# A change to a kernel

A Trainium2 kernel in Tile. Each change is traced through the code before it is run; then its result is given, and at the end why.

## The inputs

From the reference program:

~~~python
D_MODEL = 1024
BATCH = 1
SEQ = 2048
DEPTH = 1
PLE_DIM = 256
EPS = 1e-6
GM_WIDTH = 512
GM_GROUPS = 8
GM_CHUNK = 128
HG_HEADS = 4
HG_KEY = 128
HG_VAL = 128
HG_CHUNK = 64
HG_KW = HG_HEADS * HG_KEY
HG_VW = HG_HEADS * HG_VAL
IN_SPLITS = [GM_WIDTH, GM_WIDTH, HG_KW, HG_KW, HG_VW, HG_VW, D_MODEL, D_MODEL]
IN_COLS = sum(IN_SPLITS)
N_GROUPS = 4
EXP_PER_GROUP = 8
N_EXPERTS = N_GROUPS * EXP_PER_GROUP
TOP_K = 2
D_EXPERT = 512
MOE_BLOCK = 128
kernel_name = "hybrid_gmlp_hgrn2_hmoe_block"
_drawn_inputs = setup_inputs
def setup_inputs(seed: int = 0) -> dict:
    key = jax.random.key(seed)
    ks = jax.random.split(key, 24)
    def nrm(k, shape, scale):
        return jax.random.normal(k, shape, jnp.float32) * scale
    def gain(k, shape):
        return 1.0 + 0.05 * jax.random.normal(k, shape, jnp.float32)
    L = DEPTH
    return {
        "x": nrm(ks[0], (BATCH, SEQ, D_MODEL), 1.0),
        "p": nrm(ks[1], (DEPTH, BATCH, SEQ, PLE_DIM), 1.0),
        "g_mix": gain(ks[2], (L, D_MODEL)),
        "w_in": nrm(ks[3], (L, D_MODEL, IN_COLS), D_MODEL ** -0.5),
        "gm_ln_g": gain(ks[4], (L, GM_WIDTH)),
        "gm_ln_b": nrm(ks[5], (L, GM_WIDTH), 0.02),
        "gm_w_sp": nrm(ks[6], (L, GM_GROUPS, GM_CHUNK, GM_CHUNK), 0.1 * GM_CHUNK ** -0.5),
        "gm_b_sp": gain(ks[7], (L, GM_GROUPS, GM_CHUNK)),
        "w_up_a": nrm(ks[8], (L, GM_WIDTH, D_MODEL), GM_WIDTH ** -0.5),
        "hg_lb_param": gain(ks[9], (L + 1, HG_KW)),
        "hg_norm_g": gain(ks[10], (L, HG_VW)),
        "w_up_b": nrm(ks[11], (L, HG_VW, D_MODEL), HG_VW ** -0.5),
        "w_out": nrm(ks[12], (L, D_MODEL, D_MODEL), D_MODEL ** -0.5),
        "g_ffn": gain(ks[13], (L, D_MODEL)),
        "w_grp": nrm(ks[14], (L, D_MODEL, N_GROUPS), D_MODEL ** -0.5),
        "w_exp": nrm(ks[15], (L, D_MODEL, N_EXPERTS), D_MODEL ** -0.5),
        "w1": nrm(ks[16], (L, N_EXPERTS, D_MODEL, D_EXPERT), D_MODEL ** -0.5),
        "w3": nrm(ks[17], (L, N_EXPERTS, D_MODEL, D_EXPERT), D_MODEL ** -0.5),
        "w2": nrm(ks[18], (L, N_EXPERTS, D_EXPERT, D_MODEL), D_EXPERT ** -0.5),
        "g_ple": gain(ks[19], (L, D_MODEL)),
        "w_pg": nrm(ks[20], (L, D_MODEL, D_MODEL), D_MODEL ** -0.5),
        "w_ple": nrm(ks[21], (L, PLE_DIM, D_MODEL), PLE_DIM ** -0.5),
        "g_final": gain(ks[22], (D_MODEL,)),
    }
def setup_inputs(seed=0):
    import zlib
    import numpy as np
    out = dict(_drawn_inputs(seed))
    spreads = {}
    factors = {'gm_ln_g': 26.176, 'gm_ln_b': 42.9, 'hg_lb_param': 21.832, 'g_ple': 6.708}
    for name, (base, spread) in spreads.items():
        noise = np.random.default_rng([zlib.crc32(name.encode()), seed]).standard_normal(out[name].shape)
        drawn = base * np.exp(spread * noise) if base else spread * noise
        out[name] = __import__('jax').numpy.asarray(drawn.astype(out[name].dtype))
    for name, factor in factors.items():
        out[name] = (out[name] * factor).astype(out[name].dtype)
    return out
~~~

## The kernel

This version passes the check below. Parts that the changes do not touch are left out, as marked.

~~~python
from contextlib import ExitStack
import concourse.bass as bass
import concourse.tile as tile
from concourse import mybir
from concourse._compat import with_exitstack
from concourse.masks import make_identity
F32 = mybir.dt.float32
F32R = mybir.dt.float32r
BF16 = mybir.dt.bfloat16
I32 = mybir.dt.int32
U32 = mybir.dt.uint32
U8 = mybir.dt.uint8
AF = mybir.ActivationFunctionType
OP = mybir.AluOpType
AX = mybir.AxisListType
SYNC = mybir.DependencyInfo(mybir.DependencyClass.Sync, mybir.DependencyReason.DATA)
NOSYNC = mybir.DependencyInfo(mybir.DependencyClass.NoSync, mybir.DependencyReason.DATA)
PSUM = bass.MemoryType.PSUM
DRAM = bass.MemoryType.DRAM
T = 2048
D = 1024
KT = D // 128
NT = T // 128
TB = 512
NB = T // TB
MB = TB // 128
GW = 512
HW = 512
NH = 4
PLE = 256
NG = 4
EPG = 8
NE = 32
DE = 512
EPS = 1e-6
BIG = 1e30
GB = 7
RB = 3
UB = 40
MLB = 4
MID1 = 2
MID2 = 2
FILL = (-1, 4, -1, -1, -1, -1, -1, -1, -1, -1, -1, 2, -1, 1, -1)
def bcast_rows(ap, n, parts=128):
    return bass.AP(tensor=ap.tensor, offset=ap.offset, ap=[[0, parts], [1, n]])
def token_rows(vec, tv, pgrp):
    vec.tensor_single_scalar(tv, tv, 1, op=OP.arith_shift_right)
    vec.tensor_scalar(tv, tv, 4.0, pgrp, op0=OP.mult, op1=OP.add)
@with_exitstack
def tile_hybrid_block(ctx: ExitStack, tc: tile.TileContext, a, out):
    nc = tc.nc
    vec, act, pool, pe = nc.vector, nc.scalar, nc.gpsimd, nc.tensor
    x = a["x"][0]
    p_in = a["p"][0, 0]
    w_in = a["w_in"][0]
    out_r = out[0]
    const = ctx.enter_context(tc.tile_pool(name="const", bufs=1))
    dram = ctx.enter_context(tc.tile_pool(name="dram", bufs=1, space=DRAM))
    h2_d = dram.tile([T * 4, D // 4], F32, name="h2_d")
    tab_d = dram.tile([NE * T, 1], I32, name="tab_d")
    y_d = dram.tile([2 * T, D], F32, name="y_d")
    ple_d = [dram.tile([128, D], F32, name=f"ple_d{m}") for m in range(NT)]
    x1_d = [dram.tile([128, D], F32, name=f"x1_d{m}") for m in range(NT)]
    ps_a = ctx.enter_context(tc.tile_pool(name="ps_a", bufs=4, space=PSUM))
    ps_b = ctx.enter_context(tc.tile_pool(name="ps_b", bufs=4, space=PSUM))
    def mm():
        return ps_a.tile([128, 512], F32, name="pa")
    def px():
        return ps_b.tile([128, 512], F32, name="pb")
    ident = const.tile([128, 128], F32, name="ident")
    make_identity(nc, ident)
    eps = const.tile([128, 1], F32, name="eps")
    vec.memset(eps, EPS)
    gate = const.tile([128, NT, 2], F32, name="gate")
    counts = const.tile([1, NE], I32, name="counts")
    pgrp = const.tile([128, 1], F32, name="pgrp")
    plowf = const.tile([128, 1], F32, name="plowf")
    junk = const.tile([128, 512], BF16, name="junk")
    def after(ins, first):
        tc.add_manual_dep(ins.ins, first.ins.name, NOSYNC, reason="order on one engine")
    def rsqrt(y, v, tmp):
        vec.tensor_scalar(y.bitcast(I32), v.bitcast(I32), -0.5, 1597463007.0, op0=OP.mult, op1=OP.add)
        for _ in range(3):
            vec.tensor_tensor(tmp, y, y, op=OP.mult)
            vec.scalar_tensor_tensor(tmp, tmp, -0.5, v, op0=OP.mult, op1=OP.mult)
            vec.scalar_tensor_tensor(y, tmp, 1.5, y, op0=OP.add, op1=OP.mult)
    def rms_scale(ss, n, pl):
        rs = pl.tile([128, n], F32, name="rs")
        tmp = pl.tile([128, n], F32, name="tmp")
        tot = pl.tile([128, n], F32, name="tot")
        vec.tensor_tensor(tot, ss[:, :, 0], ss[:, :, 1], op=OP.add)
        vec.tensor_scalar(tot, tot, 1.0 / D, EPS, op0=OP.mult, op1=OP.add)
        rsqrt(rs, tot, tmp)
        return rs
    with ExitStack() as fin, ExitStack() as route_ctx, ExitStack() as moe_ctx:
        mix_ctx = ExitStack()
        mr = route_ctx.enter_context(tc.tile_pool(name="mr", bufs=1))
        rt = route_ctx.enter_context(tc.tile_pool(name="rt", bufs=1))
        sm = route_ctx.enter_context(tc.tile_pool(name="sm", bufs=2))
        wx = route_ctx.enter_context(tc.tile_pool(name="wx", bufs=8))
        gran = mix_ctx.enter_context(tc.tile_pool(name="gran", bufs=GB, side="right"))
        wraw = mix_ctx.enter_context(tc.tile_pool(name="wraw", bufs=RB, side="right"))
        hp = mix_ctx.enter_context(tc.tile_pool(name="hp", bufs=1, side="right"))
        mc = mix_ctx.enter_context(tc.tile_pool(name="mc", bufs=1, side="right"))
        wk = mix_ctx.enter_context(tc.tile_pool(name="wk", bufs=UB, side="right"))
        def u(name, dt=F32):
            return wk.tile([128, TB], dt, name=name, tag="u")
        def mcols(name, src, n):
            t = mc.tile([128, n], F32, name=name)
            nc.sync.dma_start(t, src.rearrange("(n p) -> p n", p=128))
            return t
        def wgran(src, n2, n3):
            raw = wraw.tile([128, n2, n3], F32, name="wraw", tag="wraw")
            nc.sync.dma_start(raw, src)
            hi = gran.tile([128, n2, n3], F32R, name="whi", tag="whi")
            lo = gran.tile([128, n2, n3], F32R, name="wlo", tag="wlo")
            act.activation(hi, raw, AF.Copy)
            vec.tensor_tensor(lo, raw, hi.bitcast(F32), op=OP.subtract)
            return hi, lo
        def split(src):
            hi = u("hi", F32R)
            act.activation(hi, src, AF.Copy)
            lo = u("lo", F32R)
            vec.tensor_tensor(lo, src, hi.bitcast(F32), op=OP.subtract)
            return hi, lo
        def fm(w, c0, xs):
            n_k = w.shape[0] // 128
            wv = w.rearrange("(h k p) c -> h p k c", p=128, k=4)
            ps = mm()
            for kh in range(n_k // 4):
                hi, lo = wgran(wv[kh][:, :, c0:c0 + 128], 4, 128)
                for k4 in range(4):
                    k = 4 * kh + k4
                    xhi, xlo = xs[k]
                    pe.matmul(ps, hi[:, k4], xhi, start=k == 0, stop=False)
                    pe.matmul(ps, hi[:, k4], xlo, start=False, stop=False)
                    pe.matmul(ps, lo[:, k4], xhi, start=False, stop=k == n_k - 1)
            return ps
        def tm(w, c0, xs):
            n_k = w.shape[0] // 128
            wv = w.rearrange("(h k p) c -> h p k c", p=128, k=2)
            ps = [mm() for _ in range(2)]
            for kh in range(n_k // 2):
                hi, lo = wgran(wv[kh][:, :, c0:c0 + 256], 2, 256)
                for k2 in range(2):
                    k = 2 * kh + k2
                    xhi, xlo = xs[k]
                    for m in range(MB):
                        o = ps[m // 2][:, (m % 2) * 256:(m % 2) * 256 + 256]
                        s = slice(m * 128, m * 128 + 128)
                        st = k == 0 and m % 2 == 0
                        pe.matmul(o, xhi[:, s], hi[:, k2], start=st, stop=False, skip_group_check=True)
                        pe.matmul(o, xhi[:, s], lo[:, k2], start=False, stop=False, skip_group_check=True)
                        pe.matmul(o, xlo[:, s], hi[:, k2], start=False, stop=k == n_k - 1, skip_group_check=True)
            return ps
        mc.tile([128, 1024], F32, name="gap")
        gmix = mcols("gmix", a["g_mix"][0], KT)
        C = {}
        def setup_hgrn():
            C["hng"] = mcols("hng", a["hg_norm_g"][0], NH)
            lbp = [mcols(f"lbp{i}", a["hg_lb_param"][i], NH) for i in range(2)]
            lbm = mc.tile([128, NH], F32, name="lbm")
            vec.tensor_tensor(lbm, lbp[0], lbp[1], op=OP.max)
            for i in range(2):
                vec.tensor_tensor(lbp[i], lbp[i], lbm, op=OP.subtract)
                act.activation(lbp[i], lbp[i], AF.Exp)
            vec.tensor_tensor(lbm, lbp[0], lbp[1], op=OP.add)
            vec.reciprocal(lbm, lbm)
            C["lb"] = lb = mc.tile([128, NH], F32, name="lb")
            vec.tensor_tensor(lb, lbp[0], lbm, op=OP.mult)
            C["oml"] = oml = mc.tile([128, NH], F32, name="oml")
            vec.tensor_scalar(oml, lb, -1.0, 1.0, op0=OP.mult, op1=OP.add)
            C["moml"] = moml = mc.tile([128, NH], F32, name="moml")
            vec.tensor_scalar(moml, oml, -1.0, None, op0=OP.mult)
            C["ones"] = ones = mc.tile([128, 128], F32, name="ones")
            vec.memset(ones, 1.0 / 128.0)
            C["cmask"] = cmask = mc.tile([128, TB], F32, name="cmask")
# ... lines 178 to 184 left out
            C["amask"] = amask = mc.tile([128, 4, 128], U8, name="amask")
            vec.tensor_copy(amask, af)
            C["attm"] = [mc.tile([128, 4, 128], F32, name=f"attm{i}") for i in range(2)]
            C["qz"] = [mc.tile([128, 4, 2, 128], F32, name=f"qz{i}") for i in range(2)]
# ... lines 189 to 191 left out
            C["S0"] = [[mc.tile([128, 128], F32, name=f"S0_{h}_{i}") for i in range(2)] for h in range(NH)]
            for h in range(NH):
                vec.memset(C["S0"][h][0], 0.0)
        def setup_gmlp():
            C["lng"] = mcols("lng", a["gm_ln_g"][0], 4)
            C["wspT"] = wspT = mc.tile([128, 8, 128], F32, name="wspT")
# ... lines 198 to 206 left out
            C["gmB"] = gmB = mc.tile([128, 4, 128], F32, name="gmB")
# ... lines 208 to 222 left out
        def setup_route():
            C["gffn"] = gffn = mr.tile([128, D], F32, name="gffn")
            pool.dma_start(gffn, bcast_rows(a["g_ffn"][0], D))
            C["wr"] = wr = mr.tile([128, KT, 100], F32R, name="wr")
            vec.memset(wr.bitcast(F32), 0.0)
            wrf = u("wrf")[:, :KT * 36].rearrange("p (k c) -> p k c", c=36)
            for w, c0, c1 in ((a["w_grp"][0], 0, NG), (a["w_exp"][0], NG, NG + NE)):
                wv = w.rearrange("(h r P j) c -> r P h j c", h=2, r=4, P=4)
                for r in range(4):
# ... lines 232 to 236 left out
            C["iota32"] = iota32 = mr.tile([128, NE], F32, name="iota32")
            pool.iota(iota32, pattern=[[1, NE]], base=0, channel_multiplier=0, allow_small_or_imprecise_dtypes=True)
            C["wt4"] = wt4 = mr.tile([128, MB, NG], F32, name="wt4")
            pool.iota(wt4, pattern=[[0, MB], [-1, NG]], base=NG, channel_multiplier=0,
                      allow_small_or_imprecise_dtypes=True)
            C["tokval"] = tokval = mr.tile([128, NT, 2], I32, name="tokval")
            pool.iota(tokval, pattern=[[256, NT], [1, 2]], base=0, channel_multiplier=2)
            C["before"] = before = mr.tile([128, 128], BF16, name="before")
# ... lines 245 to 247 left out
            C["onesb"] = onesb = mr.tile([128, 128], BF16, name="onesb")
            vec.memset(onesb, 1.0)
            C["acc"] = acc = mr.tile([128, NE], BF16, name="acc")
            vec.memset(acc, 0.0)
            pidx = sm.tile([128, 1], I32, name="pidx")
            plow = sm.tile([128, 1], I32, name="plow")
# ... lines 254 to 259 left out
            tiv = tini.rearrange("p (c f) -> p c f", f=128)
            pool.iota(tini, pattern=[[0, NE * 4], [32, 4]], base=2 * T, channel_multiplier=0)
            vec.tensor_scalar(tini, tini, plowf, None, op0=OP.add)
            pool.dma_start(tab_d.rearrange("(c p f) o -> p c (f o)", p=128, f=128), tiv)
        def load_x(b):
            xs = []
            ss = sm.tile([128, MB, 2], F32, name="ss")
            for m in range(MB):
                r0 = b * TB + m * 128
                hs = []
                for c in range(2):
                    xt = wx.tile([128, TB], F32, name="xt", tag="xt")
                    nc.sync.dma_start(xt, x[r0:r0 + 128, 512 * c:512 * c + 512])
                    act.activation(junk, xt, AF.Square, accum_out=ss[:, m, c:c + 1])
                    hs.append(xt)
                xs.append(hs)
            rs = rms_scale(ss, MB, sm)
            for c in range(2):
                for m in range(MB):
                    vec.tensor_scalar(xs[m][c], xs[m][c], rs[:, m:m + 1], None, op0=OP.mult)
            return xs
        def build_h(xs):
            h = []
            for k in range(KT):
# ... lines 284 to 287 left out
                hi = hp.tile([128, TB], F32R, name=f"hhi{k}")
                lo = hp.tile([128, TB], F32R, name=f"hlo{k}")
                act.activation(hi, pt, AF.Copy, scale=gmix[:, k:k + 1])
                vec.scalar_tensor_tensor(lo, pt, gmix[:, k:k + 1], hi.bitcast(F32), op0=OP.mult, op1=OP.subtract)
                h.append((hi, lo))
            return h
        def head(b, h, it, h_t):
# ... lines 295 to 345 left out
            for c in range(8):
                dst = sg[c // 4][:, c % 4] if c < 7 else C["S0"][h][(b + 1) % 2]
                vec.scalar_tensor_tensor(dst, Ss[c], eb[:, c * 64 + 63:c * 64 + 64], pd[c % 2][:, c // 2],
                                         op0=OP.mult, op1=OP.add)
                Ss.append(dst)
            po = px()
            for m in range(MB):
# ... lines 353 to 366 left out
        def gmlp(h_t):
# ... lines 368 to 374 left out
            for f in range(4):
                ps = fm(w_in, 128 * f, h_t)
                t = u("ut")
                act.activation(t, ps, AF.Gelu_apprx_tanh)
                ut.append(t)
            mv = sm.tile([128, MB, 2], F32, name="mv")
            for m in range(MB):
                st = sm.tile([128, 6], F32, name="st")
                vec.bn_stats(st, vt[m])
                vec.bn_aggr(mv[:, m], st)
            vr = sm.tile([128, MB], F32, name="vr")
            vy = sm.tile([128, MB], F32, name="vy")
            vtmp = sm.tile([128, MB], F32, name="vtmp")
            vec.tensor_scalar(vr, mv[:, :, 1], EPS, None, op0=OP.add)
            rsqrt(vy, vr, vtmp)
            for m in range(MB):
                vec.tensor_scalar(vt[m], vt[m], mv[:, m, 0:1], vy[:, m:m + 1], op0=OP.subtract, op1=OP.mult)
            ya = []
            for j in range(4):
# ... lines 394 to 404 left out
                vec.tensor_tensor(t1, t1, ut[j], op=OP.mult)
                ya.append(split(t1))
            return ya
        def gated(w_up, gate0, j, h_t, y):
            ps = fm(w_in, gate0 + 128 * j, h_t)
            s = u("sgate")
            act.activation(s, ps, AF.Sigmoid)
            ps = fm(w_up, 128 * j, y)
            vec.tensor_tensor(s, ps, s, op=OP.mult)
            return s
        scat = []
        def load_x1(b):
            x1 = []
            for m in range(MB):
                r0 = b * TB + m * 128
                hs = []
                for c in range(2):
                    xr = wx.tile([128, TB], F32, name="x1l", tag="xt") if b + 1 == NB else u("x1")
                    nc.sync.dma_start(xr, x[r0:r0 + 128, 512 * c:512 * c + 512])
                    hs.append(xr)
                x1.append(hs)
            return x1
        def out_proj(b, mg, x1):
            ss = sm.tile([128, MB, 2], F32, name="ss1")
# ... lines 429 to 442 left out
        def router(b, x1, ss, new, new_h):
            rs = rms_scale(ss, MB, sm)
            h2 = []
            for m in range(MB):
# ... lines 447 to 455 left out
                for c in range(2):
                    pool.dma_start(h2_d[mt * 512:(mt + 1) * 512].rearrange("(t P) c -> t P c", P=4)[:, 2 * c:2 * c + 2],
                                      hx[c].rearrange("p (P f) -> p P f", P=2))
                h2.append(hx)
            yield
            pl = mm()
            def logits(k, hi, lo):
                if k == 0:
                    pe.matmul(pl[:100], C["wr"][:, k], hi, start=True, stop=False)
                pe.matmul(pl[:36], C["wr"][:, k, 0:36], lo, start=False, stop=False)
                if k:
                    pe.matmul(pl[:100], C["wr"][:, k], hi, start=False, stop=k == KT - 1)
            parts = []
            for k in range(KT):
# ... lines 470 to 475 left out
                vec.tensor_tensor(lo, pt, hi.bitcast(F32), op=OP.subtract)
                parts.append((k, hi, lo))
                if k:
                    logits(*parts[k - 1])
# ... lines 480 to 488 left out
        def route(b, pt):
            L = rt.tile([128, MB, 36], F32, name="L")
# ... lines 491 to 493 left out
            gm = rt.tile([128, MB], F32, name="gm")
            vec.tensor_reduce(gm, gl, axis=AX.X, op=OP.max)
            gmb = gm[:, :, None].to_broadcast([128, MB, NG])
            ge = rt.tile([128, MB, NG], F32, name="ge")
            vec.tensor_tensor(ge, gl, gmb, op=OP.subtract)
            act.activation(ge, ge, AF.Exp)
            pg = rt.tile([128, MB], F32, name="pg")
            vec.tensor_reduce(pg, ge, axis=AX.X, op=OP.add)
            vec.reciprocal(pg, pg)
            gq = rt.tile([128, MB, NG], F32, name="gq")
            vec.tensor_tensor(gq, gl, gmb, op=OP.is_equal)
            vec.tensor_tensor(gq, gq, C["wt4"], op=OP.mult)
            gw = rt.tile([128, MB], F32, name="gw")
            vec.tensor_reduce(gw, gq, axis=AX.X, op=OP.max)
            vec.tensor_tensor(gq, C["wt4"], gw[:, :, None].to_broadcast([128, MB, NG]), op=OP.is_equal)
            vec.tensor_scalar(gq, gq, -1.0, BIG, op0=OP.add, op1=OP.mult)
            ep = rt.tile([128, MB, NE], F32, name="ep")
            vec.tensor_tensor(ep.rearrange("p m (g e) -> p m g e", g=NG),
                              L[:, :, NG:].rearrange("p m (g e) -> p m g e", g=NG),
                              gq[:, :, :, None].to_broadcast([128, MB, NG, EPG]), op=OP.add)
            m8 = rt.tile([128, MB, 8], F32, name="m8")
            i8 = rt.tile([128, MB, 8], U32, name="i8")
# ... lines 516 to 518 left out
            ed = rt.tile([128, MB], F32, name="ed")
            vec.tensor_tensor(ed, m8[:, :, 1], m8[:, :, 0], op=OP.subtract)
            act.activation(ed, ed, AF.Exp)
            er = rt.tile([128, MB], F32, name="er")
            vec.tensor_scalar(er, ed, 1.0, None, op0=OP.add)
            vec.reciprocal(er, er)
            gs = slice(b * MB, (b + 1) * MB)
# ... lines 526 to 528 left out
            ef = rt.tile([128, MB, 2], F32, name="ef")
            vec.tensor_copy(ef, i8[:, :, 0:2])
            oh = rt.tile([128, MB, 2, NE], F32, name="oh")
            for j in range(2):
                vec.tensor_tensor(oh[:, :, j], C["iota32"][:, None, :].to_broadcast([128, MB, NE]),
                                  ef[:, :, j:j + 1].to_broadcast([128, MB, NE]), op=OP.is_equal)
            ab = rt.tile([128, MB, NE], BF16, name="ab")
            vec.tensor_tensor(ab, oh[:, :, 0], oh[:, :, 1], op=OP.add)
            yield
            pr = px().rearrange("p (m c) -> p m c", m=MB)
            for m in range(MB):
                pe.matmul(pr[:, m, 0:NE], C["before"], ab[:, m], start=True, stop=False)
                for mm in range(m):
                    pe.matmul(pr[:, m, 0:NE], C["onesb"], ab[:, mm], start=False, stop=False)
                pe.matmul(pr[:, m, 0:NE], C["onesb"], C["acc"], start=False, stop=True)
            rk = rt.tile([128, MB, 2], F32, name="rk")
            for j in range(2):
                vec.tensor_tensor(oh[:, :, j], pr[:, :, 0:NE], oh[:, :, j], op=OP.mult)
                vec.tensor_reduce(rk[:, :, j], oh[:, :, j], axis=AX.X, op=OP.add)
            for m in range(MB):
                vec.tensor_tensor(C["acc"], C["acc"], ab[:, m], op=OP.add)
            ri = rt.tile([128, MB, 2], I32, name="ri")
            vec.tensor_copy(ri, rk)
            r7 = rt.tile([128, MB, 2], I32, name="r7")
            vec.tensor_single_scalar(r7, ri, 7, op=OP.arith_shift_right)
            r31 = rt.tile([128, MB, 2], I32, name="r31")
            vec.tensor_single_scalar(r31, ri, 31, op=OP.bitwise_and)
            r5 = rt.tile([128, MB, 2], I32, name="r5")
# ... lines 557 to 559 left out
            ad = rt.tile([128, MB, 2], I32, name="ad")
            vec.scalar_tensor_tensor(ad, ef, 4.0, r7, op0=OP.mult, op1=OP.add)
            for m in range(MB):
                for j in range(2):
                    sc = pool.indirect_dma_start(
                        out=tab_d, out_offset=bass.IndirectOffsetOnAxis(ap=ad[:, m, j:j + 1], axis=0),
                        in_=C["tokval"][:, b * MB + m, j:j + 1], in_offset=None)
                    for o in scat:
                        tc.declare_no_dep(sc.ins, o.ins, reason="different slots")
                    scat.append(sc)
            yield
        def u_pair():
            return [u("hx") for _ in range(2)]
        xs = load_x(0)
        h_t = build_h(xs)
        pend = None
        for b in range(NB):
            if b == 0:
# ... lines 578 to 598 left out
            for j in range(8):
                s = gated(a["w_up_b"][0], 4096, j, h_t, yb)
                vec.tensor_tensor(s, ma[j], s, op=OP.add)
                mg.append(split(s))
            if b + 1 < NB:
                h_t = build_h(xs)
            pend = (b, x1, out_proj(b, mg, x1))
        mix_ctx.close()
        r13 = [fin.enter_context(tc.tile_pool(name="r13a", bufs=8, side="right", reuse_waits="tile"))]
        xe = moe_ctx.enter_context(tc.tile_pool(name="xe", bufs=1, side="right", reuse_waits="tile"))
        r13.append(moe_ctx.enter_context(tc.tile_pool(name="r13b", bufs=8, side="right", reuse_waits="tile")))
        rw = moe_ctx.enter_context(tc.tile_pool(name="rw", bufs=1, side="right", reuse_waits="tile"))
        def load_expert(e, extra=False, wait=None):
            w13, w2 = {}, {}
            for f in range(4):
                for n, w in ((0, a["w1"][0, e]), (1, a["w3"][0, e])):
                    if extra:
                        t = xl.tile([128, KT, 128], F32, name="w13x", tag="xlo" if n else "xhi", bufs=1)
                    else:
                        t = r13[e % 2].tile([128, KT, 128], F32, name="w13r", tag="w13")
                    ld = nc.sync.dma_start(t, w.rearrange("(k p) c -> p k c", p=128)[:, :, 128 * f:128 * f + 128])
                    if wait is not None:
                        tc.add_manual_dep(ld.ins, wait.ins.name, SYNC, reason="the rows come first")
                    w13[n, f] = t
            for k in range(4):
                if extra:
                    t = xl.tile([128, D], F32, name="w2x", tag="xlo" if k % 2 else "xhi", bufs=1)
                else:
                    t = rw.tile([128, D], F32, name="w2r", tag="w2", bufs=8)
# ... lines 628 to 632 left out
        def load_table():
            for bb in range(2):
                tv = tokidx[bb]
                src = tab_d[bb * 4096:(bb + 1) * 4096]
                nc.sync.dma_start(tv, bass.AP(tensor=src.tensor, offset=src.offset, ap=[[0, 4], [128, 32], [1, 128]]))
                vec.tensor_copy(traw[bb], tv)
                token_rows(vec, tv, pgrp)
        def gather(g, idx):
            for q in range(4):
                ins = pool.indirect_dma_start(out=g[:, q], out_offset=None, in_=h2_d,
                                              in_offset=bass.IndirectOffsetOnAxis(ap=idx[:, q:q + 1], axis=0),
                                              bounds_check=4 * T - 1, oob_is_err=False)
            return ins
        def turn(xt, bb, g):
            return vec.transpose(xt[:, :, bb].rearrange("p k (q i) -> p k q i", i=32),
                                 g.rearrange("p q (k j) -> p k q j", j=32))
        def put(y, idx):
            st = pool.indirect_dma_start(out=y_d, out_offset=bass.IndirectOffsetOnAxis(ap=idx, axis=0),
                                         in_=y, in_offset=None, bounds_check=2 * T - 1, oob_is_err=False)
            for o in puts:
                tc.declare_no_dep(st.ins, o.ins, reason="rows of other assignments")
            puts.append(st)
        def y_store(py, idx):
            y = xe.tile([128, D], F32, name="y", tag="y", bufs=3)
            act.activation(y[:, 0:512], py[0], AF.Copy)
            vec.tensor_copy(y[:, 512:], py[1])
            put(y, idx)
        def one_block(xt, w13, w2, idx, mid):
            gt = []
            for f in range(4):
# ... lines 663 to 666 left out
                s = xl.tile([128, 256], F32, name="s", tag="s", bufs=2)
                act.activation(s[:, 0:128], ph[:, 0, 0:128], AF.Silu)
                g = xl.tile([128, 256], F32, name="g", tag="g", bufs=4)
                gate_ins = vec.tensor_tensor(g[:, 0:128], ph[:, 1, 0:128], s[:, 0:128], op=OP.mult)
                gt.append(g)
                if f == MID1:
                    mid(gate_ins)
# ... lines 674 to 678 left out
        def ple():
            wple = [wsplit_tiles(1, D) for _ in range(2)]
            raws, pts = [], []
            for k in range(2):
                raw = xe.tile([128, D], F32, name="praw", tag="y", bufs=3)
                nc.sync.dma_start(raw, a["w_ple"][0, 128 * k:128 * k + 128])
                raws.append(raw)
            for k in range(2):
                t = xe.tile([128, 2, MB, PLE], F32, name="pt", tag="xt", bufs=2)
                for i in range(2):
                    r0 = (2 * k + i) * TB
                    nc.sync.dma_start(t[:, i], p_in[r0:r0 + TB].rearrange("(m p) c -> p m c", p=128))
                    pts.append(t[:, i])
            nxt.append(load_expert(0))
            for raw, (hi, lo) in zip(raws, wple):
                hi_ins.append(act.activation(hi[:, 0], raw, AF.Copy))
                lo_ins.append(pool.tensor_tensor(lo[:, 0], raw, hi[:, 0].bitcast(F32), op=OP.subtract))
            yield
            for m4 in range(NB):
                t = pts[m4]
                if m4 == 0:
                    for g in gbs[0] + gbs[1]:
                        after(pool.memset(g, 0.0), lo_ins[1])
                phi, plo = wsplit_tiles(2, TB)
                for k in range(2):
                    pp = px()
                    for m in range(MB):
                        pe.transpose(pp[:, m * 128:(m + 1) * 128], t[:, m, k * 128:(k + 1) * 128], ident)
                    act.activation(phi[:, k], pp, AF.Copy)
                    vec.tensor_tensor(plo[:, k], pp, phi[:, k].bitcast(F32), op=OP.subtract)
                for m in range(MB):
                    s = slice(m * 128, (m + 1) * 128)
                    o = xe.tile([128, D], F32, name="po", tag="y", bufs=3)
                    for c in range(2):
                        cs = slice(512 * c, 512 * c + 512)
                        ps = mm()
                        for k in range(2):
                            whi, wlo = wple[k]
                            pe.matmul(ps, phi[:, k, s], whi[:, 0, cs], start=k == 0, stop=False)
                            pe.matmul(ps, phi[:, k, s], wlo[:, 0, cs], start=False, stop=False)
                            pe.matmul(ps, plo[:, k, s], whi[:, 0, cs], start=False, stop=k == 1)
                        act.activation(o[:, cs], ps, AF.Copy)
                    nc.sync.dma_start(ple_d[m4 * MB + m], o)
                    yield
        def wsplit_tiles(n2, n3):
            return (xe.tile([128, n2, n3], F32R, name="ehi", tag="ehi", bufs=MLB),
                    xe.tile([128, n2, n3], F32R, name="elo", tag="elo", bufs=MLB))
        def wsplit(raw, n2, n3):
            hi, lo = wsplit_tiles(n2, n3)
            act.activation(hi, raw, AF.Copy)
            vec.tensor_tensor(lo, raw, hi.bitcast(F32), op=OP.subtract)
            return hi, lo
        def two_blocks(xt, w13, w2, idx, mid):
            xf = lambda t, k: t[:, k].rearrange("p b t -> p (b t)")
            xhi = xl.tile([128, KT, 2, 128], F32R, name="xhi", tag="xhi", bufs=1)
            xlo = xl.tile([128, KT, 2, 128], F32R, name="xlo", tag="xlo", bufs=1)
            gt = []
            for f in range(4):
                ph = mm().rearrange("p (n c) -> p n c", n=2)
                for n in range(2):
                    if f:
                        hi, lo = wsplit(w13[n, f], KT, 128)
                    for k in range(KT):
                        if f == 0:
                            pe.matmul(ph[:, n], w13[n, f][:, k], xf(xt, k), start=k == 0, stop=k == KT - 1)
                        else:
                            pe.matmul(ph[:, n], hi[:, k], xf(xhi, k), start=k == 0, stop=False)
                            pe.matmul(ph[:, n], hi[:, k], xf(xlo, k), start=False, stop=False)
                            pe.matmul(ph[:, n], lo[:, k], xf(xhi, k), start=False, stop=k == KT - 1)
                if f == 0:
                    act.activation(xhi, xt, AF.Copy)
                    vec.tensor_tensor(xlo, xt, xhi.bitcast(F32), op=OP.subtract)
                s = xl.tile([128, 256], F32, name="s", tag="s", bufs=2)
                act.activation(s, ph[:, 0], AF.Silu)
                g = xl.tile([128, 256], F32, name="g", tag="g", bufs=4)
                vec.tensor_tensor(g, ph[:, 1], s, op=OP.mult)
                ghi = xl.tile([128, 256], F32R, name="ghi", tag="ghi", bufs=4)
                act.activation(ghi, g, AF.Copy)
                glo = xl.tile([128, 256], F32R, name="glo", tag="glo", bufs=4)
                lo_op = vec.tensor_tensor(glo, g, ghi.bitcast(F32), op=OP.subtract)
                gt.append((ghi, glo))
                if f == MID2:
                    mid(lo_op)
            py = [[px() for _ in range(2)] for _ in range(2)]
            for k in range(4):
                hi, lo = wsplit(w2[k], 1, D)
                ghi, glo = gt[k]
                for bb in range(2):
                    bs = slice(128 * bb, 128 * bb + 128)
                    for c in range(2):
                        cs = slice(512 * c, 512 * c + 512)
                        pe.matmul(py[bb][c], ghi[:, bs], hi[:, 0, cs], start=k == 0, stop=False)
                        pe.matmul(py[bb][c], ghi[:, bs], lo[:, 0, cs], start=False, stop=False)
                        pe.matmul(py[bb][c], glo[:, bs], hi[:, 0, cs], start=False, stop=k == 3)
            for bb in range(2):
                y_store(py[bb], idx[bb])
        def new_xt():
            return xe.tile([128, KT, 2, 128], F32, name="xt", tag="xt", bufs=2)
        def fetch(e):
            for bb in range(2):
                g = gather(gbs[e % 2][bb], tokidx[bb][:, 4 * e:4 * e + 4])
            return g
        def h_pair():
            t = r13[1].tile([128, 2, 512], F32, name="hxp", tag="w13")
            return [t[:, 0], t[:, 1]]
        def h_new(name, dt=F32):
            return r13[1].tile([128, 512], dt, name=name, tag="w13")
        gbs = [[xe.tile([128, 4, 256], F32, name=f"gb{i}_{j}") for i in range(2)] for j in range(2)]
        hi_ins, lo_ins = [], []
        fill = ple()
        next(fill)
        yi = xe.tile([128, 2, NE], I32, name="yi")
        traw = [xe.tile([128, 128], I32, name=f"traw{bb}") for bb in range(2)]
        tokidx = [xe.tile([128, 128], I32, name=f"tv{bb}") for bb in range(2)]
        for m in range(MB):
            sq = act.activation(junk, pend[1][m][1], AF.Square, accum_out=pend[2][:, m, 1:2])
            after(sq, hi_ins[1])
        next(fill)
        for m in range(MB):
            for c in range(2):
                st = pool.dma_start(x1_d[NT - MB + m][:, 512 * c:512 * c + 512], pend[1][m][c])
                after(st, lo_ins[1])
        last = router(*pend, h_new, h_pair)
        for w in FILL:
            if w < 0:
                next(last)
            else:
                for _ in range(w):
                    next(fill)
        pt = px()
        pe.matmul(pt[:, 0:NE], C["onesb"], C["acc"], start=True, stop=True)
        vec.tensor_copy(counts, pt[0:1, 0:NE])
        load_table()
        rows0 = fetch(0)
        fetch(1)
        for bb in range(2):
            for q in range(4):
                vec.tensor_copy(yi[32 * q:32 * q + 32, bb],
                                traw[bb][32 * q:32 * q + 32].rearrange("p (e q) -> p q e", q=4)[:, q])
        for _ in fill:
            pass
        route_ctx.close()
        nxt = nxt[0]
        xl = moe_ctx.enter_context(tc.tile_pool(name="xl", bufs=1, reuse_waits="tile"))
        xt = new_xt()
        for bb in range(2):
            turn(xt, bb, gbs[0][bb])
        for e in range(NE):
            w13, w2 = nxt
            behind = fetch(e + 2) if e + 2 < NE else None
            done = len(nc.cur_bb.bb.instructions)
            n = nc.values_load(counts[0:1, e:e + 1], min_val=0, max_val=T)
            if behind is not None:
                for i in nc.cur_bb.bb.instructions[done:]:
                    if i.engine == behind.ins.engine:
                        tc.add_manual_dep(i, behind.ins.name, NOSYNC, reason="order on one engine")
            xn = None
            if e + 1 < NE:
                nxt = load_expert(e + 1, wait=None if e else rows0)
                xn = new_xt()
            else:
                pgraw = [r13[0].tile([128, D], F32, name="pgraw", tag="w13") for _ in range(KT)]
                for k in range(KT):
                    nc.sync.dma_start(pgraw[k], a["w_pg"][0, 128 * k:128 * k + 128])
            def mid(first):
                if xn is not None:
                    for bb in range(2):
                        after(turn(xn, bb, gbs[(e + 1) % 2][bb]), first)
            with tc.If(n > 128) as cmp:
                two_blocks(xt, w13, w2, [yi[:, bb, e:e + 1] for bb in range(2)], mid)
                with tc.If(n > 256):
                    with tc.For_i(256, n, 128) as r:
                        tv = xe.tile([128, 4], I32, name="tvd", tag="tvd", bufs=1)
                        for q in range(4):
                            nc.sync.dma_start(
                                tv[32 * q:32 * q + 32],
                                tab_d[bass.ds(r * 32, 4096)].rearrange("(i e q) o -> i e (q o)", e=NE, q=4)[:, e])
                        yv = xe.tile([128, 1], I32, name="yvd", tag="yvd", bufs=1)
                        for q in range(4):
                            vec.tensor_copy(yv[32 * q:32 * q + 32], tv[32 * q:32 * q + 32, q:q + 1])
                        token_rows(vec, tv, pgrp)
                        gx = xe.tile([128, 4, 256], F32, name="ehi", tag="ehi", bufs=MLB)
                        vec.memset(gx, 0.0)
                        gather(gx, tv)
                        xd = xe.tile([128, KT, 1, 128], F32, name="elo", tag="elo", bufs=MLB)
                        turn(xd, 0, gx)
                        dw13, dw2 = load_expert(e, True)
                        one_block(xd, dw13, dw2, yv, lambda first: None)
            with cmp.Else():
                one_block(xt, w13, w2, yi[:, 0, e:e + 1], mid)
            xt = xn
        moe_ctx.close()
        wg_p = fin.enter_context(tc.tile_pool(name="wg_p", bufs=1, side="right", reuse_waits="tile"))
        fp = fin.enter_context(tc.tile_pool(name="fp", bufs=3, side="right", reuse_waits="tile"))
        fs = fin.enter_context(tc.tile_pool(name="fs", bufs=3, side="right", reuse_waits="tile"))
        gple = fs.tile([128, KT], F32, name="gple", bufs=1)
        gfin = fs.tile([128, D], F32, name="gfin", bufs=1)
        y_v = y_d.rearrange("(m p j) d -> m p j d", p=128, j=2)
        def rms(src):
            ss = fs.tile([128, 1, 2], F32, name="ss")
            for c in range(2):
                act.activation(junk, src[:, 512 * c:512 * c + 512], AF.Square, accum_out=ss[:, :, c])
            return rms_scale(ss, 1, fs)
        def fetch_rows(mt):
            xt = fp.tile([128, D], F32, name="xt", bufs=4)
            nc.sync.dma_start(xt, x1_d[mt])
            yt = fp.tile([128, 2, D], F32, name="yt")
            nc.sync.dma_start(yt, y_v[mt])
            pt = fp.tile([128, D], F32, name="pt")
            nc.sync.dma_start(pt, ple_d[mt])
            return xt, yt, pt
        def front(mt, rows):
            xt, yt, pt = rows
            for j in range(2):
                vec.scalar_tensor_tensor(xt, yt[:, j], gate[:, mt, j:j + 1], xt, op0=OP.mult, op1=OP.add)
            rs = rms(xt)
            hn = fp.tile([128, D], F32, name="hn", bufs=2)
            vec.tensor_scalar(hn, xt, rs, None, op0=OP.mult)
            hhi = fp.tile([128, KT, 128], F32R, name="hhi")
            hlo = fp.tile([128, KT, 128], F32R, name="hlo")
            for k2 in range(2):
                pp = px().rearrange("p (k c) -> p k c", k=4)
                for k4 in range(4):
                    k = 4 * k2 + k4
                    pe.transpose(pp[:, k4], hn[:, k * 128:(k + 1) * 128], ident)
                for k4 in range(4):
                    k = 4 * k2 + k4
                    act.activation(hhi[:, k], pp[:, k4], AF.Copy, scale=gple[:, k:k + 1])
                    vec.scalar_tensor_tensor(hlo[:, k], pp[:, k4], gple[:, k:k + 1], hhi[:, k].bitcast(F32),
                                             op0=OP.mult, op1=OP.subtract)
            return xt, pt, hhi, hlo
        def product(st):
            xt, pt, hhi, hlo = st
            pss = []
            for c in range(2):
                cs = slice(512 * c, 512 * c + 512)
                ps = mm()
                for k in range(KT):
                    hi, lo = wpg[k]
                    pe.matmul(ps, hhi[:, k], hi[:, cs], start=k == 0, stop=False)
                    pe.matmul(ps, hhi[:, k], lo[:, cs], start=False, stop=False)
                    pe.matmul(ps, hlo[:, k], hi[:, cs], start=False, stop=k == KT - 1)
                pss.append(ps)
            return pss
        def back(mt, st, pss):
            xt, pt, hhi, hlo = st
            for c in range(2):
                cs = slice(512 * c, 512 * c + 512)
                sg = fp.tile([128, 512], F32, name="sg")
                act.activation(sg, pss[c], AF.Sigmoid)
                vec.tensor_tensor(sg, sg, pt[:, cs], op=OP.mult)
                vec.tensor_tensor(xt[:, cs], xt[:, cs], sg, op=OP.add)
            rs = rms(xt)
            vec.scalar_tensor_tensor(xt, xt, rs, gfin, op0=OP.mult, op1=OP.mult)
            pool.dma_start(out_r[mt * 128:(mt + 1) * 128], xt)
        rows = fetch_rows(0)
        nc.sync.dma_start(gple, a["g_ple"][0].rearrange("(n p) -> p n", p=128))
        rows1 = fetch_rows(1)
        nc.sync.dma_start(gfin, bcast_rows(a["g_final"], D))
        wpg = []
        for k in range(KT):
            hi = wg_p.tile([128, D], F32R, name=f"pghi{k}")
            lo = wg_p.tile([128, D], F32R, name=f"pglo{k}")
            act.activation(hi, pgraw[k], AF.Copy)
            (pool if k % 2 else vec).tensor_tensor(lo, pgraw[k], hi.bitcast(F32), op=OP.subtract)
            wpg.append((hi, lo))
        sts = {0: front(0, rows), 1: front(1, rows1)}
        for mt in range(NT):
            pss = product(sts[mt])
            if mt + 2 < NT:
                sts[mt + 2] = front(mt + 2, fetch_rows(mt + 2))
            back(mt, sts.pop(mt), pss)
_INS = ["x", "p", "g_mix", "w_in", "gm_ln_g", "gm_ln_b", "gm_w_sp", "gm_b_sp", "w_up_a", "hg_lb_param",
        "hg_norm_g", "w_up_b", "w_out", "g_ffn", "w_grp", "w_exp", "w1", "w3", "w2", "g_ple", "w_pg",
        "w_ple", "g_final"]
def kernel(**inputs):
    import numpy as np
    import concourse.bacc as bacc
    from concourse.bass_utils import run_bass_kernel_spmd
    nc = bacc.Bacc("TRN2", target_bir_lowering=False, num_devices=1)
    arrays, aps = {}, {}
    for name in _INS:
        arr = np.ascontiguousarray(inputs[name])
        arrays[f"in_{name}_dram"] = arr
        aps[name] = nc.dram_tensor(f"in_{name}_dram", arr.shape, mybir.dt.from_np(arr.dtype),
                                   kind="ExternalInput").ap()
    o = nc.dram_tensor("out_0_dram", (1, T, D), F32, kind="ExternalOutput").ap()
    with tile.TileContext(nc) as tc:
        tile_hybrid_block(tc, aps, o)
# ... lines 968 to 970 left out
~~~

## The check

Each version is built for the chip and then run in the instruction-level simulator with its race detector on. The run must end, and the outputs must be finite and agree with the reference within bounds. A version can fail by a data race, a semaphore race, a deadlock, NaN or inf, wrong values, a read of memory that it has not written, or a refusal by the build. The simulator fills memory that was never written with NaN and refuses most reads of bytes that still belong to an earlier tile. Tile gives a tile its slot at its first write; tiles of one tag take their slots in the order in which the code first writes them, while other ready work may be reordered; a deadlock over slots is found when the kernel is built. The race detector takes semaphore waits and drains, with what follows from them, as order. Queue order serves between TensorE's matmuls and transposes, except in the row-tile case below; on another engine it does not order a compute instruction's write after an earlier compute instruction's read, whatever the distance. It also counts as data races, when nothing orders them, two engines on one PSUM bank and 32-partition quadrant, reads included; two matmuls from different row tiles of one tiling mode into one bank and quadrant; and two Pool instructions in which different Q7 cores both read or both write the same 16 partitions, the cores being counted from each operand's start partition. A wait on an engine's compute instruction covers its earlier compute instructions. Most reads of SBUF or PSUM bytes last written under another tensor's name are refused, padding included.

## Change 1, to the kernel above

~~~diff
--- before.py
+++ after.py
@@ -38,6 +38,7 @@
 RB = 3
 UB = 40
 MLB = 4
+NR = 32
 MID1 = 2
 MID2 = 2
 FILL = (-1, 4, -1, -1, -1, -1, -1, -1, -1, -1, -1, 2, -1, 1, -1)
@@ -823,13 +824,25 @@
         xt = new_xt()
         for bb in range(2):
             turn(xt, bb, gbs[0][bb])
+        loads, ns = {}, []
+        def load_counts(es):
+            first = {}
+            for e in reversed(es):
+                done = len(nc.cur_bb.bb.instructions)
+                ns.append((e, nc.values_load(counts[0:1, e:e + 1], min_val=0, max_val=T)))
+                for i in nc.cur_bb.bb.instructions[done:]:
+                    loads.setdefault(e, []).append(i)
+                    if i.engine in first:
+                        tc.add_manual_dep(i, first[i.engine].name, NOSYNC, reason="order on one engine")
+                    first[i.engine] = i
         for e in range(NE):
+            if e % NR == 0:
+                load_counts(range(e, min(e + NR, NE)))
             w13, w2 = nxt
+            n = dict(ns)[e]
             behind = fetch(e + 2) if e + 2 < NE else None
-            done = len(nc.cur_bb.bb.instructions)
-            n = nc.values_load(counts[0:1, e:e + 1], min_val=0, max_val=T)
-            if behind is not None:
-                for i in nc.cur_bb.bb.instructions[done:]:
+            if e == 0:
+                for i in loads[e]:
                     if i.engine == behind.ins.engine:
                         tc.add_manual_dep(i, behind.ins.name, NOSYNC, reason="order on one engine")
             xn = None
~~~

### Trace

1. The diff, hunk by hunk.
- `NR = 32` is a new host-side constant, equal to `NE`.
- `loads, ns = {}, []` and `load_counts(es)` are added after the two first `turn` calls. The helper issues `nc.values_load(counts[0:1, e:e + 1], ...)` for each expert in reversed order and chains loads of one engine with NOSYNC edges.
- In the expert loop, `load_counts` runs when `e % NR == 0`, and `n` becomes `dict(ns)[e]`.
- The per-expert `values_load` after `fetch(e + 2)` goes away. The edge behind the gather is kept only for `e == 0`, over `loads[0]`.
- No tile, tag, PSUM bank or shape changes. The memory touched is `counts` [1, 32] I32, plus sequencer registers.

2. Host loop by hand. At e = 0, `0 % 32 == 0`, so `es = range(0, 32)` and the helper visits 31, 30, ..., 0. `ns` then holds 32 pairs and `loads` has keys 31 to 0. At e = 1, `1 % 32` is 1, so nothing is loaded and `dict(ns)[1]` is the pair made at trip 0. At e = 17 and e = 31 the same holds. Every key exists before its use, with no duplicate, and each `n` belongs to its own expert because the slice and the key share the same `e`.

3. Who writes `counts`, and can a load read it early? The writer is `vec.tensor_copy(counts, pt[0:1, 0:NE])`, which covers all 32 columns under the name `counts`, before `load_table()`. No printed line writes `counts` afterwards. Slices 0 to 31 lie inside the [1, NE] tile. `values_load` passes through the Tile hook as an ordinary read of a tracked tile, so each engine's first load gets its wait on the vector copy. `counts` sits in pool `const`, bufs 1, which lives to the end of the kernel, so `route_ctx.close()` does not release it. Moving 31 reads earlier meets no later write, which rules out a stale value.

4. Direction of the chain. In `tc.add_manual_dep(i, first[i.engine].name, NOSYNC, ...)`, the helper `after(ins, first)` shows that the first argument comes later. For expert 30 on Pool, the load is placed after expert 31's load. If one `values_load` emits several instructions on one engine, the second is placed after the first, which is also creation order. The last link is expert 0. All edges go backwards in creation order, so the chain alone has no cycle.

5. The edge for e = 0 points forward. `load_counts` runs before `behind = fetch(e + 2)`, and then `tc.add_manual_dep(i, behind.ins.name, NOSYNC, ...)` puts the Pool load of expert 0 after a gather created later. Can a cycle close? The last gather of `fetch(2)` writes `gbs[0][1]` and reads `tokidx[1]`. Its needs include the vector `turn(xt, 1, gbs[0][1])`, the earlier gather into that buffer, `token_rows`, and `router`'s stores to `h2_d`. None of these reads a count register. `turn` needs `fetch(0)`, issued well before. Loads 31 to 1 on Pool are not behind the gather, and the gather is not behind any load. The graph is therefore Pool loads 31..1, then load 0, with gather 2 feeding load 0 only. No circle forms there. The instruction and the gather lie in one block, since no `tc.If` opens between them.

6. Is `behind` ever None where it is used? Only e = 0 reaches `behind.ins.engine`, and `0 + 2 < 32`, so it is the Pool gather. For e ≥ 1 the removed edge had only ordered a load made in the same trip; there is no such load now. The gathers keep their data edges from `gbs[e % 2]` (written by `fetch`, read by `turn`), so trip 1's `fetch(3)` still waits for the turn of `gbs[1]` issued in `mid` of trip 0.

7. Values across control flow. `n` for expert 17 is loaded in the block before the first `tc.If` and is used at `tc.If(n > 128)`, `tc.If(n > 256)` and `tc.For_i(256, n, 128)` in trip 17. The blocks between are If/Else and a nested loop that neither reload nor rewrite that value in printed lines. The defining block dominates all later ones. `values_load` returns a value rather than a bare register, and each load makes a new one, so the stale-register hazard does not arise from an overwrite.

8. Register pressure. Up to 32 values stay live per engine at trip 0, against one at a time before. Within trip 0 the nested `For_i` adds its index `r`, the address expression `r * 32`, and comparison temporaries on top. Live values fall by one each trip: 31 at trip 1, 15 at trip 17, 1 at trip 31. Does this overflow the register file and make the build refuse? The Trainium skill does not say how many registers a sequencer has, and no printed line bounds it. Allocation is automatic, with virtual registers freed at last use. This remains the one real exposure; nothing printed shows that about 32 plus a handful is too many.

9. Semaphores and loops. Loads of 31 experts leave the trips, so their waits on `counts` leave with them. Those waits had been met since the first. No increment is attached to a reader other than what Tile generates. `counts` gets no later writer, so no write must wait for these reads. The nested loop's semaphore reset sits behind its full barrier and involves no load.

10. Neighbours on each engine. On Sync the loads stand before or among the `load_expert(1)` DMAs, whose slots in `r13[1]` are released by `router` work finished in earlier code; a load waits only on the vector copy, which precedes them. On TensorE, ScalarE and VectorE the loads wait on that same copy. Pool loads 31 to 1 may run before `fetch(2)`, delaying it slightly; that is time only.

11. Weighing. Indices, keys, writers and edges close. The riskiest new access is the early read of `counts[0:1, 31:32]`, closed by the full-width `vec.tensor_copy(counts, pt[0:1, 0:NE])`, never repeated. The residual risk is the build refusing for registers, with the forward edge of step 5 a smaller one. The forecast is a pass, with a build refusal as the main alternative.

Verdict before the run: it passes the check (chance of passing: 60 in 100).

### Result

The version passed the check.

## Why change 1 passed

A near version deadlocked:

~~~text
DeadlockException: Deadlock detected!
Tile w13r_15602 (needed by I-15603, InstDMACopy from kernel.py::620) is waiting for a slot of tag 'w13' of pool 'r13a' (bufs=8); all of that tag's slots are held by w13r_13768, w13r_13770, w13r_13772, w13r_13774, w13r_13776, w13r_13778, w13r_13780, w13r_13782.
Tile w2r_15618 (needed by I-15619, InstDMACopy from kernel.py::629) is waiting for a slot of tag 'w2' of pool 'rw' (bufs=8); all of that tag's slots are held by w2r_13784, w2r_13786, w2r_13788, w2r_13790, w2r_14995, w2r_14997, w2r_14999, w2r_15001.
[cut]
~~~

From that version to this one:

~~~diff
--- before.py
+++ after.py
@@ -842,5 +842,5 @@
             n = dict(ns)[e]
             behind = fetch(e + 2) if e + 2 < NE else None
-            if behind is not None:
+            if e == 0:
                 for i in loads[e]:
                     if i.engine == behind.ins.engine:
~~~

The deciding rule comes from the code and from graph order: a cycle of dependencies cannot be scheduled. `load_counts` visits `reversed(es)`, so expert 0's load ends the chain on each engine, behind the loads of experts 31 to 1.

The version that passes adds the gather edge only under `if e == 0:`. Expert 0's Pool load then follows the last gather of `fetch(2)`, which refills `gbs[0]`. The `turn` calls on that buffer, `turn(xt, bb, gbs[0][bb])`, stand before the expert loop and need no count, so the graph closes no circle.

With `if behind is not None:`, expert 1's load also waits for the gather of `fetch(3)`. That gather refills `gbs[1]`, so it follows the `turn` that `mid` issues inside `tc.If(n > 128)` or its `Else` of trip 0. That block needs expert 0's count, whose load stands behind expert 1's. The circle closes.

The message shows the consequence, not the circle itself. All eight `w13` slots of `r13a` are held, likely by expert 0, while a tile of likely expert 2 waits. The eight `w2` slots are likely split between experts 0 and 1. The blocks that would release them never get scheduled.

Before the change each count was loaded in its own trip, so its edge made no earlier count wait for it.

On a chip. No chip run of this version is shown, and a pass in the simulator leaves that open.

The trace in hindsight. Step 5 decided it: it asked whether the edge to a later-created gather closes a circle, and found that the `fetch(2)` gather needs only work that reads no count. Step 4 supplied the chain that ends in expert 0, and step 6 noted that `fetch(3)` waits for the `turn` in `mid` of trip 0, without joining it to the chain. Step 8 left the register count open, and the build's acceptance settles that about 32 live values fit. Steps 3, 7 and 10 rested partly on unseen `values_load` behaviour, and step 10 also on the partly omitted `router`. Step 11 called the early read of `counts` the riskiest new access and ranked the edge of step 5 below the registers; the near version shows the edge was the tighter place.

To carry over. When per-iteration loads are hoisted into one chain on an engine, check every surviving manual edge from a chained load to later work: if that work needs a block gated by a load further down the chain, the order is circular.
